# A change to a kernel

A Trainium2 kernel in raw Bass. Each change is traced through the code before it is run; then its result is given, and at the end why.

## The inputs

From the reference program:

~~~python
D_MODEL = 1024
BATCH = 1
SEQ = 256
DEPTH = 1
DEC_BATCH = 8
DEC_SEQ = 8
PAST_LEN = 2048
PAGE_SIZE = 128
N_META = 16
D_MIX = D_MODEL
C_A = D_MIX // 2
HEAD_A = 64
H_A = C_A // HEAD_A
C_B = D_MIX - C_A
CONV_W = 31
D_DECAY_LORA = 64
D_AAA_LORA = 64
D_GATE_LORA = 128
SHIFT_COLS = 3 * C_A + D_DECAY_LORA + D_AAA_LORA + D_GATE_LORA
IN_COLS = SHIFT_COLS + 2 * C_B
N_EXPERTS = 32
TOP_K = 4
D_FF = D_MODEL
SWIGLU_LIMIT = 7.0
SWIGLU_ALPHA = 1.702
MOE_BLOCK = 128
RMS_EPS = 1e-5
LN_EPS = 1e-5
GN_EPS = 64e-5
kernel_name = "rwkv7_conformer_conv_moe_hybrid_step"
~~~

The reference program's inputs, by name, type and shape:

~~~text
x_prompt: float32 [1, 256, 1024]
x_sample: float32 [8, 8, 1024]
state_wkv: float32 [1, 8, 8, 64, 64]
state_shift: float32 [1, 8, 1792]
state_conv: float32 [1, 8, 30, 512]
meta_tokens: float32 [16, 1024]
norm_mix: float32 [1, 1024]
w_in: float32 [1, 1024, 2816]
tshift_mu: float32 [1, 1792]
decay_w0: float32 [1, 512]
decay_w2: float32 [1, 64, 512]
iclr_a0: float32 [1, 512]
iclr_a2: float32 [1, 64, 512]
gate_g2: float32 [1, 128, 512]
k_k: float32 [1, 512]
k_a: float32 [1, 512]
r_k: float32 [1, 8, 64]
lnx_w: float32 [1, 512]
lnx_b: float32 [1, 512]
glu_b: float32 [1, 1024]
dw_weight: float32 [1, 31, 512]
dw_bias: float32 [1, 512]
conv_ln_w: float32 [1, 512]
conv_ln_b: float32 [1, 512]
w_out: float32 [1, 1024, 1024]
norm_ffn: float32 [1, 1024]
w_router: float32 [1, 1024, 32]
b_router: float32 [1, 32]
w_gate: float32 [1, 32, 1024, 1024]
b_gate: float32 [1, 32, 1024]
w_up: float32 [1, 32, 1024, 1024]
b_up: float32 [1, 32, 1024]
w_down: float32 [1, 32, 1024, 1024]
b_down: float32 [1, 32, 1024]
norm_final: float32 [1024]
~~~

## The kernel

This version passes the check below. Parts that the changes do not touch are left out, as marked.

~~~python
from contextlib import ExitStack
import concourse.bass as bass
from concourse import mybir
ALU = mybir.AluOpType
ACT = mybir.ActivationFunctionType
AX = mybir.AxisListType
F32 = mybir.dt.float32
BF16 = mybir.dt.bfloat16
I32 = mybir.dt.int32
U32 = mybir.dt.uint32
P = 128
DM = 1024
KC = DM // P
META, SEQ = 16, 256
NPR = META + SEQ
NSEQ, SL = 8, 8
NSA = NSEQ * SL
NT = NPR + NSA
TILES = [(0, 128), (128, 128), (256, NT - 256)]
CA, CB = 512, 512
NH, HD = 8, 64
NPAIR = NH // 2
# ... lines 23 to 36 left out
C = 64
# ... lines 38 to 42 left out
CHUNKS = [0, 64, 128, 192, 256, NPR]
LEVELS = [6, 6, 6, 6, 4, 3]
EXTP = HIST + NPR
EXTS = HIST + SL
def build(nc, a):
    ctx = ExitStack()
    with ctx:
# ... lines 50 to 62 left out
        arena = ctx.enter_context(nc.sbuf_tensor("arena", [P, arena_words], F32))
        cursor = [0]
        def shaped(v, *shape):
            if len(shape) == 2:
                return v.rearrange("p (a b) -> p a b", b=shape[1])
            if len(shape) == 3:
                return v.rearrange("p (a b c) -> p a b c", b=shape[1], c=shape[2])
            return v
        def take(*shape, dt=F32):
            n = 1
            for d in shape:
                n *= d
            words = (n + 1) // 2 if dt == BF16 else n
            v = arena[:, cursor[0]:cursor[0] + words]
            cursor[0] += words
            assert cursor[0] <= arena_words, (cursor[0], arena_words)
            if dt != F32:
                v = v.bitcast(dt)
            return shaped(v, *shape)
        def b3(ap, n):
            return ap.unsqueeze(2).broadcast_to([ap.shape[0], ap.shape[1], n])
        def b2(ap, n):
            return ap.unsqueeze(1).broadcast_to([ap.shape[0], n, ap.shape[1]])
        ident = take(P)
        ones = take(P)
# ... lines 88 to 94 stand in the diff
        rowf = take(1)
        tribf = take(P, dt=BF16)
        onesbf = take(P, dt=BF16)
        vecA = take(80)
        vecW = take(CW * 4)
        vecS = take(NSEQ * NBA)
# ... lines 101 to 110 left out
        Zc = take(NPAIR, HD)
        ZBD = take(NPAIR, P)
        mixer_start = cursor[0]
        rT, kT, vT, ldT, kkT, bT, gT, bonT, yT, zT = [take(4, NT) for _ in range(10)]
        zsBD = take(NSEQ * NPAIR, P)
# ... lines 116 to 125 left out
        def load_unit(sp, t):
            if t >= RING:
                sp.wait_ge(unit_used, t - RING + 1)
            if t < UNITS_IN:
                n = IN_ORDER[t]
                src = a["w_in"][0].rearrange("(c p) n -> p c n", p=P)[:, :, n * 256:(n + 1) * 256]
                sp.dma_start(slot(t, 256), src).then_inc(unit_landed[t % RING], 16)
            else:
                u = OUT_ORDER[t - UNITS_IN]
                src = a["w_out"][0].rearrange("(c p) n -> p c n", p=P)[:, 2 * u:2 * u + 2, :]
                sp.dma_start(slot(t, DM), src).then_inc(unit_landed[t % RING], 16)
        def wait_unit(eng, t):
            eng.wait_ge(unit_landed[t % RING], 16 * (t // RING + 1))
        def diag(ap, i):
            return ap[64 * i:64 * i + 64, :, 64 * i:64 * i + 64]
        def half(ap, i):
            return ap[64 * i:64 * i + 64]
        def chain(eng, s):
            n = [0]
            def link(ins):
                n[0] += 1
                ins.then_inc(s, 1)
                eng.wait_ge(s, n[0])
# ... lines 149 to 166 left out
        icol, irow, ixor, itmp, rowm = [yi[:, P * i:P * i + P].bitcast(I32) for i in range(5)]
# ... lines 168 to 236 left out
        with nc.Block() as block:
            @block.sync
            def _(sp):
# ... lines 240 to 302 left out
            def _(act):
# ... lines 304 to 335 left out
                for n, cb in enumerate(order):
                    wait_proj(act, n)
                    src = bank[:, n % 4, 0:NT]
# ... lines 339 to 386 left out
                nc.scalar.copy(csT[0:NSA, :], bank[0:NSA, 2, :]).then_inc(cout_copied, 1)
                for g in range(8):
                    act.wait_ge(s0_turned, g + 1)
                    src = shaped(bank[0:64, g % 2, :], 4, P)
                    for i in range(2):
                        nc.scalar.copy(zsBD[64 * i:64 * i + 64, 4 * g:4 * g + 4, 64 * i:64 * i + 64],
                                       src[:, :, 64 * i:64 * i + 64]).then_inc(s0_read, 1)
            @block.tensor
            def _(pe):
# ... lines 396 to 399 left out
                nc.tensor.transpose(bank[:, 7, 2 * P:2 * P + NSEQ * NBA], vrow[0:NSEQ * NBA, 2, :],
                                    ident[0:NSEQ * NBA, 0:NSEQ * NBA]).then_inc(rows_turned, 1)
# ... lines 402 to 449 left out
                nc.tensor.transpose(bank[0:NBA * (1 + NSEQ), 0, 0:P], lastc[:, :], ident).then_inc(last_turned, 1)
# ... lines 451 to 470 left out
            @block.vector
            def _(dve):
                link = chain(dve, dve_step)
                V = nc.vector
                dve.wait_ge(iota_done, 2)
# ... lines 476 to 482 stand in the diff
                V.tensor_copy(rowf, irow[:, 0:1])
                V.tensor_copy(slot_iota, icol[:, 0:C])
                V.tensor_copy(exp_iota, icol[:, 0:NE])
                link(V.tensor_scalar(rowm, irow, 63, None, ALU.bitwise_and))
                link(V.tensor_scalar(itmp, ixor, 63, None, ALU.bitwise_and))
                for l in range(7):
# ... lines 489 to 497 stand in the diff
                V.tensor_tensor(strict[:, 1, :], strict[:, 0, :], geq[:, 3, :], ALU.mult)
                V.tensor_tensor(incl[:, 1, :], incl[:, 0, :], geq[:, 3, :], ALU.mult)
                link(V.tensor_scalar(itmp, rowm, 3, None, ALU.logical_shift_right))
                link(V.tensor_tensor(seqrow, itmp[:, 0:NSEQ], icol[:, 0:NSEQ], ALU.is_equal))
                dve.wait_ge(x_in, 16 * 5)
# ... lines 503 to 545 left out
                for i, cb in enumerate(a_order):
                    b = i % 2
                    dst = [rT, kT, vT][cb // 4][:, cb % 4, :] if cb < 12 else lor_in[:, cb - 12, :]
# ... lines 549 to 559 left out
                for j in range(4):
                    last = V.tensor_scalar(kkT[:, j, :], kT[:, j, :], vecA[:, V_KK + j:V_KK + j + 1], None, ALU.mult)
# ... lines 562 to 570 left out
                for j in range(4):
                    last = V.tensor_scalar(tmpA[:, j, :], bT[:, j, :], vecA[:, V_KA + j:V_KA + j + 1],
# ... lines 573 to 576 left out
                for j in range(4):
                    last = V.scalar_tensor_tensor(tmpA[:, j, :], rT[:, j, :], vecA[:, V_RK + j:V_RK + j + 1],
                                                  kT[:, j, :], ALU.mult, ALU.mult)
                last.then_inc(rk_ready, 1)
                for j in range(4):
                    dve.wait_ge(rk_sum, j + 1)
                    V.tensor_tensor(bonT[:, j, :], bank[:, 4 + j, 0:NT], vT[:, j, :], ALU.mult)
        next_stage()
        cursor[0] = mixer_end
        bufs = []
# ... lines 587 to 596 stand in the diff
            b["BtBD"] = take(NPAIR, P)
# ... lines 598 to 615 stand in the diff
        Ux = shaped(flat[:, 2048:4096], NPAIR, 512)
        zso = shaped(flat[:, 4096:6144], NPAIR, 512)
        szb = bufs[1]["BtBD"]
# ... lines 619 to 638 stand in the diff
                return bank[:, 4 * q + i, :]
            with nc.Block() as block:
                @block.gpsimd
                def _(pool):
# ... lines 643 to 649 stand in the diff
                        pool.wait_ge(S["zeroed"], 1)
                    for q, c in enumerate(pair):
                        b, ts = bufs[q], CHUNKS[c]
                        for i in range(2):
                            last = T.tensor_copy(diag(b["VBD"], i), half(vT, i)[:, :, ts:ts + C])
                        last.then_inc(S["vbd_ready"], 1)
                    for q, c in enumerate(pair):
                        b, ts = bufs[q], CHUNKS[c]
                        pool.wait_ge(S["eml_ready"], c + 1)
                        for i in range(2):
                            last = T.tensor_tensor(diag(b["BtBD"], i), half(bT, i)[:, :, ts:ts + C],
                                                   half(b["emL"], i), ALU.mult)
                        last.then_inc(S["btbd_ready"], 1)
                        pool.wait_ge(S["q_ready"], c + 1)
                        for i in range(2):
                            last = T.tensor_copy(diag(b["KqBD"], i), half(b["KqR"][:, :, 0, :], i))
                        last.then_inc(S["kqbd_ready"], 1)
                    for q, c in enumerate(pair):
                        b = bufs[q]
                        pool.wait_ge(S["vtok_ready"], c + 1)
# ... lines 670 to 695 stand in the diff
                    for q, c in enumerate(pair):
                        b = bufs[q]
                        act.wait_ge(S["ld_turned"], c + 1)
                        A.copy(b["LDtok"].rearrange("p j c -> p (j c)")[0:C, :], bk(q, 0)[0:C, :])\
                            .then_inc(S["ldtok_ready"], 1)
                        act.wait_ge(S["cum_done"], c + 1)
                        A.copy(b["Lc"], shaped(bk(q, 1)[:, 0:NPAIR * C], NPAIR, C)).then_inc(S["lc_ready"], 1)
                        act.wait_ge(S["lc_ready"], c + 1)
                        A.activation(b["emL"], b["Lc"], ACT.Exp, scale=-1.0).then_inc(S["eml_ready"], 1)
                        A.activation(b["eL"], b["Lc"], ACT.Exp).then_inc(S["el_ready"], 1)
                        act.wait_ge(S["lx_ready"], c + 1)
                        A.activation(b["eLx"], b["Lx"], ACT.Exp).then_inc(S["elx_ready"], 1)
                    for q, c in enumerate(pair):
                        b = bufs[q]
                        act.wait_ge(S["v_turned"], c + 1)
                        A.copy(b["Vtok"].rearrange("p j c -> p (j c)"), bk(q, 0)).then_inc(S["vtok_ready"], 1)
                        act.wait_ge(S["k_turned"], c + 1)
# ... lines 713 to 737 stand in the diff
                        if c == 5:
                            act.wait_ge(S["sz_done"], 1)
                            A.copy(szb.rearrange("p j c -> p (j c)"), bk(q, 3)).then_inc(S["sz_read"], 1)
                            act.wait_ge(S["szt_turned"], 1)
                            src = shaped(bk(q, 0)[0:C, :], NPAIR, P)
                            for i in range(2):
# ... lines 744 to 756 stand in the diff
                    M = nc.tensor
                    for q, c in enumerate(pair):
                        b, ts = bufs[q], CHUNKS[c]
                        for j in range(NPAIR):
                            mm = M.transpose(bk(q, 0)[0:C, j * P:j * P + P], ldT[:, j, ts:ts + C], ident)
                        mm.then_inc(S["ld_turned"], 1)
                    for q, c in enumerate(pair):
# ... lines 764 to 768 left out
                        mm.then_inc(S["cum_done"], 1)
# ... lines 770 to 773 left out
                    for q, c in enumerate(pair):
# ... lines 775 to 779 left out
                        pe.wait_ge(S["btbd_ready"], c + 1)
# ... lines 781 to 783 left out
                    for q, c in enumerate(pair):
# ... lines 785 to 787 left out
                        for j in range(NPAIR):
                            mm = M.matmul(bk(q, 1)[:, j * P:j * P + P], b["KtBD"][:, j, :],
                                          b["KqR"][:, j, :, :], start=True, stop=True)
                        mm.then_inc(S["sk_done"], 1)
                        pe.wait_ge(S["ktok_ready"], c + 1)
                        for j in range(NPAIR):
                            mm = M.matmul(bk(q, 2)[:, j * P:j * P + P], b["BtBD"][:, j, :],
                                          b["KqR"][:, j, :, :], start=True, stop=True)
# ... lines 796 to 912 stand in the diff
                    dve.wait_ge(S["zeroed"], 1)
                    for q, c in enumerate(pair):
                        b, ts = bufs[q], CHUNKS[c]
                        dve.wait_ge(S["lc_ready"], c + 1)
                        V.tensor_tensor(b["Lx"], b["Lc"], ldT[:, :, ts:ts + C], ALU.subtract)\
                            .then_inc(S["lx_ready"], 1)
                        dve.wait_ge(S["eml_ready"], c + 1)
                        for i in range(2):
                            last = V.tensor_tensor(diag(b["KtBD"], i), half(kT, i)[:, :, ts:ts + C],
                                                   half(b["emL"], i), ALU.mult)
                        last.then_inc(S["ktbd_ready"], 1)
                        dve.wait_ge(S["elx_ready"], c + 1)
                        V.tensor_tensor(b["KqR"][:, :, 0, :], kkT[:, :, ts:ts + C], b["eLx"], ALU.mult)\
                            .then_inc(S["q_ready"], 1)
                        V.tensor_tensor(b["KqR"][:, :, 1, :], rT[:, :, ts:ts + C], b["eL"], ALU.mult)\
# ... lines 928 to 930 left out
                        V.tensor_scalar(b["Btok"].rearrange("p j c -> p (j c)"), bk(q, 3), own, None, ALU.mult)\
                            .then_inc(S["btok_ready"], 1)
                    for q, c in enumerate(pair):
                        b, w = bufs[q], int(c == 5)
                        dve.wait_ge(S["sk_done"], c + 1)
                        dve.wait_ge(S["v_turned"], c + 1)
                        src = shaped(bk(q, 1), NPAIR, P)
                        for i in range(2):
                            V.tensor_tensor(diag(b["AkT"], i), half(src[:, :, 0:C], i),
                                            b2(half(strict[:, w, :], i), NPAIR), ALU.mult)
# ... lines 941 to 965 stand in the diff
                        if c < 5:
                            V.tensor_copy(b["Wc"], shaped(bk(q, 0)[:, 0:NPAIR * C], NPAIR, C))\
                                .then_inc(S["wc_ready"], 1)
                            dve.wait_ge(S["z_done"], c + 1)
# ... lines 970 to 980 stand in the diff
                                            ALU.add).then_inc(S["wc_ready"], 1)
                            dve.wait_ge(S["un_ready"], 6)
                            for j in range(NPAIR):
                                V.tensor_tensor(shaped(Ux[:, j, :], NSEQ, HD), b2(b["Un"][:, j, :], NSEQ),
                                                b3(seqrow, HD), ALU.mult).then_inc(S["ux_ready"], 1)
                            dve.wait_ge(S["y_done"], 6)
                            V.tensor_tensor(yT[:, :, NPR:NT], shaped(bk(q, 1)[:, 0:NPAIR * C], NPAIR, C),
                                            szb[:, :, C:P], ALU.add).then_inc(S["sy_read"], 1)
                            zs = zsBD.rearrange("p (s j) v -> p s j v", j=NPAIR)
                            for j, bi in enumerate((0, 3, 2, 1)):
                                dve.wait_ge(S["zs_done"], j + 1)
                                zn = shaped(zso[:, j, :], NSEQ, HD)
                                for i in range(2):
                                    last = V.tensor_tensor(
                                        half(zn, i), half(shaped(bk(q, bi), NSEQ, HD), i),
                                        zs[64 * i:64 * i + 64, :, j, 64 * i:64 * i + 64], ALU.add)
                                last.then_inc(S["state_sum"], 1)
                                dve.wait_ge(S["state_sum"], 6 + j)
                                V.tensor_tensor(zn, zn, b3(b["eL"][:, j, SL - 1:C:SL], HD), ALU.mult)\
                                    .then_inc(S["zso_ready"], 1)
# ... lines 1001 to 1077 left out
        def load_expert_unit(sp, it, n, experts):
            w, h, u = UNITS[n]
            src = (down_src if w == "w_down" else gate_src)(a[w], experts[h], u)
# ... lines 1081 to 1091 left out
        with nc.Block() as block:
            @block.sync
            def _(sp):
# ... lines 1095 to 1133 left out
            def _(pool):
# ... lines 1135 to 1493 left out
                    V.tensor_scalar(t1, bank[:, 0, :], LIMIT, None, ALU.min).then_inc(F["t1_ready"], 1)
# ... lines 1495 to 1565 left out
~~~

## The check

Each version is built for the chip and then run in the instruction-level simulator with its race detector on. The run must end, and the outputs must be finite and agree with the reference within bounds. A version can fail by a data race, a semaphore race, a deadlock, NaN or inf, wrong values, a read of memory that it has not written, or a refusal by the build. The simulator fills memory that was never written with NaN and refuses most reads of bytes that still belong to an earlier tile.

## Change 1, to the kernel above

~~~diff
--- before.py
+++ after.py
@@ -88,7 +88,7 @@
         headones = take(P)
         strict = take(2, C)
         incl = take(2, C)
-        level0 = take(P)
+        identc = take(C)
         level = take(6, C)
         seqrow = take(NSEQ)
         row16 = take(2)
@@ -476,7 +476,6 @@
                 link(V.tensor_tensor(ixor, icol, irow, ALU.bitwise_xor))
                 V.tensor_scalar(ident, ixor, 0.0, None, ALU.is_equal)
                 V.tensor_scalar(headones, ixor, 64.0, None, ALU.is_lt)
-                V.tensor_scalar(level0, ixor, 1.0, None, ALU.is_equal)
                 link(V.memset(ones, 1.0))
                 V.memset(onesbf, 1.0).then_inc(consts_done, 1)
                 V.tensor_tensor(tribf, irow, icol, ALU.is_lt)
@@ -489,9 +488,11 @@
                     last = V.tensor_scalar(geq[:, l, :], itmp[:, 0:C], float(2 ** l), None, ALU.is_ge)
                 V.tensor_tensor(strict[:, 0, :], rowm[:, 0:C], icol[:, 0:C], ALU.is_lt)
                 V.tensor_tensor(incl[:, 0, :], rowm[:, 0:C], icol[:, 0:C], ALU.is_le)
+                V.tensor_tensor(identc, rowm[:, 0:C], icol[:, 0:C], ALU.is_equal)
                 V.tensor_scalar(row16[:, 0:1], rowm[:, 0:1], 16.0, None, ALU.is_lt)
                 link(V.memset(row16[:, 1:2], 1.0))
                 link(V.tensor_tensor(level[:, :, :], geq[:, 0:6, :], geq[:, 1:7, :], ALU.subtract))
+                link(V.tensor_tensor(level[:, :, :], level[:, :, :], b2(strict[:, 0, :], 6), ALU.mult))
                 link(V.tensor_scalar(itmp, irow, NE - 1, None, ALU.bitwise_and))
                 V.tensor_tensor(expert_row, itmp[:, 0:NE], icol[:, 0:NE], ALU.is_equal)
                 link(V.tensor_scalar(geq[:, 3, :], geq[:, 3, :], -1.0, 1.0, ALU.mult, ALU.add))
@@ -587,10 +588,10 @@
         for q in range(2):
             b = {}
             b["X"] = take(NPAIR, P)
-            b["T"] = take(NPAIR, C)
-            b["Yc"] = take(NPAIR, C)
+            b["A"] = take(NPAIR, C)
+            b["n"] = [take(NPAIR, C) for _ in range(2)]
             b["tmp"] = take(NPAIR, C)
-            b["Wc"] = take(NPAIR, C)
+            b["nraw"] = take(NPAIR, C)
             b["eL"] = take(NPAIR, C)
             b["KqR"] = take(NPAIR, 2, C)
             b["KtBD"] = take(NPAIR, P)
@@ -598,18 +599,18 @@
             b["KqBD"] = take(NPAIR, P)
             b["AkT"] = take(NPAIR, P)
             b["M1T"] = take(NPAIR, C)
-            b["AbT"] = take(NPAIR, P)
             b["M2T"] = take(NPAIR, C)
             b["Ktok"] = take(NPAIR, P)
             b["Btok"] = take(NPAIR, P)
             b["Vtok"] = take(NPAIR, P)
             b["Vc"] = take(NPAIR, C)
             b["Un"] = take(NPAIR, C)
-            b["LDtok"] = b["X"]
-            b["Lc"], b["Lx"] = b["T"], b["Yc"]
-            b["emL"], b["eLx"] = b["tmp"], b["Wc"]
+            b["LDtok"] = b["Btok"]
+            b["Lc"], b["Lx"] = b["A"], b["n"][1]
+            b["emL"], b["eLx"], b["Wc"] = b["tmp"], b["n"][0], b["n"][0]
             b["VBD"] = b["AkT"]
-            b["UnBD"] = b["KtBD"]
+            b["AT"] = b["UnBD"] = b["KtBD"]
+            b["E"] = b["BtBD"]
             bufs.append(b)
         flat = arena[:, mixer_start:mixer_start + 6 * 4 * NT]
         Vx = shaped(flat[:, 0:2048], NPAIR, 512)
@@ -619,20 +620,22 @@
         names = ["zeroed", "ld_turned", "ldtok_ready", "cum_done", "lc_ready", "lx_ready", "el_ready", "eml_ready",
                  "elx_ready", "ktbd_ready", "btbd_ready", "vbd_ready", "q_ready", "kqr_ready", "kqbd_ready",
                  "k_turned", "b_turned", "v_turned", "ktok_ready", "btok_ready", "vtok_ready", "vc_ready",
-                 "sk_done", "sb_done", "sk_read", "sb_read", "x1_ready", "x1_turned", "t1_ready",
-                 "nt_done", "yc_ready", "tnt_done", "t_ready", "t_turned", "x_ready",
-                 "w_done", "wc_ready", "u_done", "un_ready", "unbd_ready", "z_done", "z_ready", "zbd_ready",
+                 "sk_done", "sb_done", "sk_read", "sb_read", "n0_ready", "n0_turned", "nraw_ready", "a0_ready",
+                 "at0_ready", "nl_ready", "an_done", "e_ready", "atn_done", "at_ready", "an2_done", "a_ready",
+                 "x_ready",
+                 "w_done", "wc_ready", "u_done", "un_ready", "unbd_ready", "z_done", "z_ready", "zbd_used",
+                 "zbd_ready",
                  "y_done", "y_read", "sz_done", "sz_read", "szt_turned", "szt_ready",
-                 "vx_ready", "ux_ready", "zs_done", "zso_ready", "scan_step", "pick_ready", "state_sum", "sy_read"]
+                 "vx_ready", "ux_ready", "zs_done", "zso_ready", "state_sum", "sy_read"]
         S = {n: lsem("scan_" + n) for n in names}
         groups = [(0, 1), (2, 3), (4, 5)]
         plan = {g: [(l, q) for l in range(1, 6) for q in range(2) if l < LEVELS[groups[g][q]]] for g in range(3)}
-        number, final, n = {}, {}, 0
+        number, inner = {}, {}
         for g in range(3):
             for l, q in plan[g]:
-                number[(g, l, q)] = n
-                n += 1
-                final[groups[g][q]] = n
+                number[(g, l, q)] = len(number)
+                if l < LEVELS[groups[g][q]] - 1:
+                    inner[(g, l, q)] = len(inner)
         def scan_block(g):
             pair = groups[g]
             def bk(q, i):
@@ -643,7 +646,7 @@
                     T = nc.gpsimd
                     if g == 0:
                         for q in range(2):
-                            for nm in ("KtBD", "BtBD", "KqBD", "AkT", "AbT"):
+                            for nm in ("X", "KtBD", "BtBD", "KqBD", "AkT"):
                                 T.memset(bufs[q][nm][:, :, :], 0.0)
                         T.memset(Zc[:, :, :], 0.0)
                         T.memset(ZBD[:, :, :], 0.0).then_inc(S["zeroed"], 1)
@@ -670,26 +673,20 @@
                         for i in range(2):
                             last = T.tensor_copy(half(b["Vc"], i), diag(b["Vtok"], i))
                         last.then_inc(S["vc_ready"], 1)
-                    for q, c in enumerate(pair):
-                        b = bufs[q]
-                        if c == 5:
-                            pool.wait_ge(S["vc_ready"], 6)
-                            pool.wait_ge(S["kqbd_ready"], 6)
-                            pool.wait_ge(S["zbd_ready"], 5)
-                            for j in range(NPAIR):
-                                T.tensor_tensor(shaped(Vx[:, j, :], NSEQ, HD), b2(b["Vc"][:, j, :], NSEQ),
-                                                b3(seqrow, HD), ALU.mult).then_inc(S["vx_ready"], 1)
-                            pool.wait_ge(S["vx_ready"], NPAIR)
-                        pool.wait_ge(S["un_ready"], c + 1)
-                        for i in range(2):
-                            last = T.tensor_copy(diag(b["UnBD"], i), half(b["Un"], i))
-                        last.then_inc(S["unbd_ready"], 1)
-                        if c < 5:
-                            pool.wait_ge(S["z_ready"], c + 1)
-                            pool.wait_ge(S["y_done"], c + 1)
-                            for i in range(2):
-                                last = T.tensor_copy(diag(ZBD, i), half(Zc, i))
-                            last.then_inc(S["zbd_ready"], 1)
+                    for l, q in plan[g]:
+                        b, m = bufs[q], number[(g, l, q)]
+                        if l == 1:
+                            pool.wait_ge(S["nraw_ready"], pair[q] + 1)
+                            pool.wait_ge(S["vc_ready"], pair[1] + 1)
+                        if l >= 3:
+                            pool.wait_ge(S["an_done"], number[(g, l - 2, q)] + 1)
+                        T.tensor_tensor(b["n"][l % 2], b["nraw"], b2(level[:, l, :], NPAIR), ALU.mult)\
+                            .then_inc(S["nl_ready"], 1)
+                    if pair[1] == 5:
+                        b = bufs[1]
+                        for j in range(NPAIR):
+                            T.tensor_tensor(shaped(Vx[:, j, :], NSEQ, HD), b2(b["Vc"][:, j, :], NSEQ),
+                                            b3(seqrow, HD), ALU.mult).then_inc(S["vx_ready"], 1)
                 @block.scalar
                 def _(act):
                     A = nc.scalar
@@ -713,25 +710,20 @@
                         own = row16[:, 0:1] if c == 4 else row16[:, 1:2]
                         A.activation(b["Ktok"].rearrange("p j c -> p (j c)"), bk(q, 2), ACT.Identity, scale=own)\
                             .then_inc(S["ktok_ready"], 1)
-                    for q, c in enumerate(pair):
-                        b = bufs[q]
-                        act.wait_ge(S["x1_turned"], c + 1)
-                        src = shaped(bk(q, 3), NPAIR, P)
-                        for i in range(2):
-                            last = A.copy(half(b["T"], i), diag(src, i))
-                        last.then_inc(S["t1_ready"], 1)
-                    for l in range(1, 6):
-                        qs = [q for q in range(2) if l < LEVELS[pair[q]]]
-                        for q in qs:
-                            b, m = bufs[q], number[(g, l, q)]
-                            act.wait_ge(S["nt_done"], m + 1)
-                            A.copy(b["Yc"], shaped(bk(q, 0)[:, 0:NPAIR * C], NPAIR, C)).then_inc(S["yc_ready"], 1)
-                        for q in qs:
-                            b, m = bufs[q], number[(g, l, q)]
-                            act.wait_ge(S["t_turned"], m + 1)
+                    for l, q in plan[g]:
+                        b, m = bufs[q], number[(g, l, q)]
+                        if (g, l, q) in inner:
+                            act.wait_ge(S["atn_done"], inner[(g, l, q)] + 1)
                             src = shaped(bk(q, 2)[0:C, :], NPAIR, P)
                             for i in range(2):
-                                last = A.copy(diag(b["X"], i), src[:, :, 64 * i:64 * i + 64])
+                                last = A.copy(diag(b["AT"], i), src[:, :, 64 * i:64 * i + 64])
+                            last.then_inc(S["at_ready"], 1)
+                            act.wait_ge(S["an2_done"], m + 1)
+                            A.copy(b["A"], shaped(bk(q, 1)[:, 0:NPAIR * C], NPAIR, C)).then_inc(S["a_ready"], 1)
+                        else:
+                            act.wait_ge(S["an2_done"], m + 1)
+                            for i in range(2):
+                                last = A.copy(diag(b["X"], i), half(shaped(bk(q, 1)[:, 0:NPAIR * C], NPAIR, C), i))
                             last.then_inc(S["x_ready"], 1)
                     for q, c in enumerate(pair):
                         b, ts = bufs[q], CHUNKS[c]
@@ -744,13 +736,17 @@
                                 last = A.copy(half(b["tmp"], i), src[:, :, 64 * i:64 * i + 64])
                             last.then_inc(S["szt_ready"], 1)
                         act.wait_ge(S["u_done"], c + 1)
-                        A.activation(b["Un"], shaped(bk(q, 2 if c == 5 else 1)[:, 0:NPAIR * C], NPAIR, C),
-                                     ACT.Identity, scale=-1.0).then_inc(S["un_ready"], 1)
-                        if c < 5:
-                            n_own = min(C, NPR - ts)
-                            act.wait_ge(S["y_done"], c + 1)
-                            A.copy(yT[:, :, ts:ts + n_own],
-                                   shaped(bk(q, 3)[:, 0:NPAIR * C], NPAIR, C)[:, :, 0:n_own])\
+                        u = shaped(bk(q, 2 if c == 5 else 1)[:, 0:NPAIR * C], NPAIR, C)
+                        A.activation(b["Un"], u, ACT.Identity, scale=-1.0).then_inc(S["un_ready"], 1)
+                        for i in range(2):
+                            last = A.activation(diag(b["UnBD"], i), half(u, i), ACT.Identity, scale=-1.0)
+                        last.then_inc(S["unbd_ready"], 1)
+                        done = ([(q - 1, c - 1)] if q == 1 and c - 1 < 5 else []) + ([(q, c)] if q == 1 and c < 5 else [])
+                        for yq, yc in done:
+                            n_own = min(C, NPR - CHUNKS[yc])
+                            act.wait_ge(S["y_done"], yc + 1)
+                            A.copy(yT[:, :, CHUNKS[yc]:CHUNKS[yc] + n_own],
+                                   shaped(bk(yq, 3)[:, 0:NPAIR * C], NPAIR, C)[:, :, 0:n_own])\
                                 .then_inc(S["y_read"], 1)
                 @block.tensor
                 def _(pe):
@@ -796,117 +792,134 @@
                         mm.then_inc(S["sb_done"], 1)
                     for q, c in enumerate(pair):
                         b = bufs[q]
-                        pe.wait_ge(S["x1_ready"], c + 1)
+                        pe.wait_ge(S["n0_ready"], c + 1)
                         pe.wait_ge(S["btok_ready"], c + 1)
                         for j in range(NPAIR):
-                            mm = M.transpose(bk(q, 3)[:, j * P:j * P + P], b["X"][:, j, :], ident)
-                        mm.then_inc(S["x1_turned"], 1)
+                            mm = M.transpose(bk(q, 3)[0:C, j * P:j * P + P], b["tmp"][:, j, :], ident)
+                        mm.then_inc(S["n0_turned"], 1)
                     for l in range(1, 6):
                         qs = [q for q in range(2) if l < LEVELS[pair[q]]]
                         for q in qs:
                             b, m = bufs[q], number[(g, l, q)]
+                            pe.wait_ge(S["nl_ready"], m + 1)
                             if l == 1:
-                                pe.wait_ge(S["t1_ready"], pair[q] + 1)
+                                pe.wait_ge(S["at0_ready"], pair[q] + 1)
                                 pe.wait_ge(S["vtok_ready"], pair[q] + 1)
+                            else:
+                                pe.wait_ge(S["at_ready"], inner[(g, l - 1, q)] + 1)
+                            for j in range(NPAIR):
+                                mm = M.matmul(bk(q, 0)[0:C, j * P:j * P + P], b["n"][l % 2][:, j, :],
+                                              b["AT"][:, j, :], start=True, stop=True)
+                            mm.then_inc(S["an_done"], 1)
+                        for q in qs:
+                            b, m = bufs[q], number[(g, l, q)]
+                            pe.wait_ge(S["e_ready"], m + 1)
+                            if l == 1:
+                                pe.wait_ge(S["a0_ready"], pair[q] + 1)
                                 pe.wait_ge(S["sb_read"], pair[q] + 1)
                                 pe.wait_ge(S["sk_read"], pair[q] + 1)
+                            else:
+                                pe.wait_ge(S["a_ready"], inner[(g, l - 1, q)] + 1)
+                            if (g, l, q) in inner:
+                                for j in range(NPAIR):
+                                    mm = M.matmul(bk(q, 2)[0:C, j * P:j * P + P], b["A"][:, j, :],
+                                                  b["E"][:, j, :], start=True, stop=True)
+                                mm.then_inc(S["atn_done"], 1)
                             for j in range(NPAIR):
-                                mm = M.matmul(bk(q, 0)[:, j * C:j * C + C], b["AbT"][:, j, :], b["T"][:, j, :],
+                                mm = M.matmul(bk(q, 1)[:, j * C:j * C + C], b["E"][:, j, :], b["A"][:, j, :],
                                               start=True, stop=True)
-                            mm.then_inc(S["nt_done"], 1)
-                        for q in qs:
-                            b, m = bufs[q], number[(g, l, q)]
-                            pe.wait_ge(S["yc_ready"], m + 1)
-                            if l > 1:
-                                pe.wait_ge(S["x_ready"], number[(g, l - 1, q)] + 1)
-                            for j in range(NPAIR):
-                                mm = M.matmul(bk(q, 1)[:, j * C:j * C + C], b["X"][:, j, :], b["Yc"][:, j, :],
-                                              start=True, stop=True)
-                            mm.then_inc(S["tnt_done"], 1)
-                        for q in qs:
-                            b, m = bufs[q], number[(g, l, q)]
-                            pe.wait_ge(S["t_ready"], m + 1)
-                            for j in range(NPAIR):
-                                mm = M.transpose(bk(q, 2)[0:C, j * P:j * P + P], b["T"][:, j, :], ident)
-                            mm.then_inc(S["t_turned"], 1)
-                    for q, c in enumerate(pair):
+                            mm.then_inc(S["an2_done"], 1)
+                    def y_part(q, lhs, rhs, start, stop):
+                        for j in range(NPAIR):
+                            mm = M.matmul(bk(q, 3)[:, j * C:j * C + C], lhs[:, j, :], rhs[:, j, :],
+                                          start=(start and j == 0), stop=(stop and j == NPAIR - 1))
+                        return mm
+                    def finish_y(q, c):
+                        pe.wait_ge(S["unbd_ready"], c + 1)
+                        y_part(q, bufs[q]["UnBD"], bufs[q]["M2T"], start=False, stop=True).then_inc(S["y_done"], 1)
+                    prompt = [(q, c) for q, c in enumerate(pair) if c < 5]
+                    for q, c in prompt:
+                        b = bufs[q]
+                        pe.wait_ge(S["vc_ready"], c + 1)
+                        if (g, LEVELS[c] - 2, q) in inner:
+                            pe.wait_ge(S["at_ready"], inner[(g, LEVELS[c] - 2, q)] + 1)
+                        for j in range(NPAIR):
+                            M.matmul(bk(q, 0)[:, j * C:j * C + C], b["AkT"][:, j, :], b["Vc"][:, j, :],
+                                     start=(j == 0), stop=False)
+                        for j in range(NPAIR):
+                            M.matmul(bk(q, 2)[:, j * C:j * C + C], b["Ktok"][:, j, :], b["Vc"][:, j, :],
+                                     start=(j == 0), stop=False)
+                    for q, c in prompt:
                         b = bufs[q]
                         pe.wait_ge(S["kqbd_ready"], c + 1)
-                        pe.wait_ge(S["vc_ready"], c + 1)
-                        pe.wait_ge(S["sk_read"], c + 1)
-                        if c < 5:
-                            if c == 0:
-                                pe.wait_ge(S["zeroed"], 1)
-                            else:
-                                pe.wait_ge(S["z_ready"], c)
-                            for j in range(NPAIR):
-                                M.matmul(bk(q, 0)[:, j * C:j * C + C], b["KqBD"][:, j, :], Zc[:, j, :],
-                                         start=True, stop=False)
-                                mm = M.matmul(bk(q, 0)[:, j * C:j * C + C], b["AkT"][:, j, :], b["Vc"][:, j, :],
-                                              start=False, stop=True)
-                            mm.then_inc(S["w_done"], 1)
-                            pe.wait_ge(S["x_ready"], final[c])
-                            pe.wait_ge(S["wc_ready"], c + 1)
-                            for j in range(NPAIR):
-                                mm = M.matmul(bk(q, 1)[:, j * C:j * C + C], b["X"][:, j, :], b["Wc"][:, j, :],
-                                              start=True, stop=True)
-                            mm.then_inc(S["u_done"], 1)
-                            pe.wait_ge(S["btok_ready"], c + 1)
-                            pe.wait_ge(S["un_ready"], c + 1)
-                            for j in range(NPAIR):
-                                M.matmul(bk(q, 2)[:, j * C:j * C + C], b["Ktok"][:, j, :], b["Vc"][:, j, :],
-                                         start=True, stop=False)
-                                mm = M.matmul(bk(q, 2)[:, j * C:j * C + C], b["Btok"][:, j, :], b["Un"][:, j, :],
-                                              start=False, stop=True)
-                            mm.then_inc(S["z_done"], 1)
-                            pe.wait_ge(S["unbd_ready"], c + 1)
-                            if c > 0:
-                                pe.wait_ge(S["zbd_ready"], c)
-                            for j in range(NPAIR):
-                                o = bk(q, 3)[:, j * C:j * C + C]
-                                M.matmul(o, ZBD[:, j, :], b["KqR"][:, j, 1, :], start=True, stop=False)
-                                M.matmul(o, b["Vtok"][:, j, :], b["M1T"][:, j, :], start=False, stop=False)
-                                mm = M.matmul(o, b["UnBD"][:, j, :], b["M2T"][:, j, :], start=False, stop=True)
-                            mm.then_inc(S["y_done"], 1)
+                        if c == 0:
+                            pe.wait_ge(S["zeroed"], 1)
                         else:
-                            o = shaped(bk(q, 3), NPAIR * 2, C)
-                            for j in range(NPAIR):
-                                for s in range(NSEQ):
-                                    mm = M.matmul(o[:, 2 * j:2 * j + 2, SL * s:SL * s + SL],
-                                                  zsBD[:, NPAIR * s + j, :],
-                                                  b["KqR"][:, j, :, SL * s:SL * s + SL], start=True, stop=True)
-                            mm.then_inc(S["sz_done"], 1)
-                            pe.wait_ge(S["x_ready"], final[c])
-                            for j in range(NPAIR):
-                                mm = M.matmul(bk(q, 1)[:, j * C:j * C + C], b["AkT"][:, j, :], b["Vc"][:, j, :],
-                                              start=True, stop=True)
-                            mm.then_inc(S["w_done"], 1)
-                            pe.wait_ge(S["sz_read"], 1)
-                            for j in range(NPAIR):
-                                mm = M.transpose(bk(q, 0)[0:C, j * P:j * P + P], szb[:, j, 0:C], ident)
-                            mm.then_inc(S["szt_turned"], 1)
-                            pe.wait_ge(S["wc_ready"], c + 1)
-                            for j in range(NPAIR):
-                                mm = M.matmul(bk(q, 2)[:, j * C:j * C + C], b["X"][:, j, :], b["Wc"][:, j, :],
-                                              start=True, stop=True)
-                            mm.then_inc(S["u_done"], 1)
-                            pe.wait_ge(S["unbd_ready"], c + 1)
-                            for j in range(NPAIR):
-                                o = bk(q, 1)[:, j * C:j * C + C]
-                                M.matmul(o, b["Vtok"][:, j, :], b["M1T"][:, j, :], start=True, stop=False)
-                                mm = M.matmul(o, b["UnBD"][:, j, :], b["M2T"][:, j, :], start=False, stop=True)
-                            mm.then_inc(S["y_done"], 1)
-                            pe.wait_ge(S["btok_ready"], c + 1)
-                            for j, i in enumerate((0, 3, 2, 1)):
-                                pe.wait_ge(S["vx_ready"], j + 1)
-                                pe.wait_ge(S["ux_ready"], j + 1)
-                                if i == 0:
-                                    pe.wait_ge(S["szt_ready"], 1)
-                                if i == 1:
-                                    pe.wait_ge(S["sy_read"], 1)
-                                M.matmul(bk(q, i), b["Ktok"][:, j, :], Vx[:, j, :], start=True, stop=False)
-                                M.matmul(bk(q, i), b["Btok"][:, j, :], Ux[:, j, :], start=False, stop=True)\
-                                    .then_inc(S["zs_done"], 1)
+                            pe.wait_ge(S["z_ready"], c)
+                        for j in range(NPAIR):
+                            mm = M.matmul(bk(q, 0)[:, j * C:j * C + C], b["KqBD"][:, j, :], Zc[:, j, :],
+                                          start=False, stop=(j == NPAIR - 1))
+                        mm.then_inc(S["w_done"], 1)
+                        if q == 1:
+                            finish_y(0, c - 1)
+                        y_part(q, b["Vtok"], b["M1T"], start=True, stop=False)
+                        pe.wait_ge(S["x_ready"], c + 1)
+                        pe.wait_ge(S["wc_ready"], c + 1)
+                        for j in range(NPAIR):
+                            mm = M.matmul(bk(q, 1)[:, j * C:j * C + C], b["X"][:, j, :], b["Wc"][:, j, :],
+                                          start=True, stop=True)
+                        mm.then_inc(S["u_done"], 1)
+                        if c > 0:
+                            pe.wait_ge(S["zbd_ready"], c)
+                        y_part(q, ZBD, b["KqR"][:, :, 1, :], start=False, stop=False).then_inc(S["zbd_used"], 1)
+                        pe.wait_ge(S["un_ready"], c + 1)
+                        for j in range(NPAIR):
+                            mm = M.matmul(bk(q, 2)[:, j * C:j * C + C], b["Btok"][:, j, :], b["Un"][:, j, :],
+                                          start=False, stop=(j == NPAIR - 1))
+                        mm.then_inc(S["z_done"], 1)
+                    finish_y(*prompt[-1])
+                    if pair[1] == 5:
+                        q, c, b = 1, 5, bufs[1]
+                        pe.wait_ge(S["kqbd_ready"], 6)
+                        pe.wait_ge(S["vc_ready"], 6)
+                        o = shaped(bk(q, 3), NPAIR * 2, C)
+                        for j in range(NPAIR):
+                            for s in range(NSEQ):
+                                mm = M.matmul(o[:, 2 * j:2 * j + 2, SL * s:SL * s + SL],
+                                              zsBD[:, NPAIR * s + j, :],
+                                              b["KqR"][:, j, :, SL * s:SL * s + SL], start=True, stop=True)
+                        mm.then_inc(S["sz_done"], 1)
+                        pe.wait_ge(S["x_ready"], c + 1)
+                        for j in range(NPAIR):
+                            mm = M.matmul(bk(q, 1)[:, j * C:j * C + C], b["AkT"][:, j, :], b["Vc"][:, j, :],
+                                          start=True, stop=True)
+                        mm.then_inc(S["w_done"], 1)
+                        pe.wait_ge(S["sz_read"], 1)
+                        for j in range(NPAIR):
+                            mm = M.transpose(bk(q, 0)[0:C, j * P:j * P + P], szb[:, j, 0:C], ident)
+                        mm.then_inc(S["szt_turned"], 1)
+                        pe.wait_ge(S["wc_ready"], c + 1)
+                        for j in range(NPAIR):
+                            mm = M.matmul(bk(q, 2)[:, j * C:j * C + C], b["X"][:, j, :], b["Wc"][:, j, :],
+                                          start=True, stop=True)
+                        mm.then_inc(S["u_done"], 1)
+                        pe.wait_ge(S["unbd_ready"], c + 1)
+                        for j in range(NPAIR):
+                            o = bk(q, 1)[:, j * C:j * C + C]
+                            M.matmul(o, b["Vtok"][:, j, :], b["M1T"][:, j, :], start=True, stop=False)
+                            mm = M.matmul(o, b["UnBD"][:, j, :], b["M2T"][:, j, :], start=False, stop=True)
+                        mm.then_inc(S["y_done"], 1)
+                        pe.wait_ge(S["btok_ready"], c + 1)
+                        for j, i in enumerate((0, 3, 2, 1)):
+                            pe.wait_ge(S["vx_ready"], j + 1)
+                            pe.wait_ge(S["ux_ready"], j + 1)
+                            if i == 0:
+                                pe.wait_ge(S["szt_ready"], 1)
+                            if i == 1:
+                                pe.wait_ge(S["sy_read"], 1)
+                            M.matmul(bk(q, i), b["Ktok"][:, j, :], Vx[:, j, :], start=True, stop=False)
+                            M.matmul(bk(q, i), b["Btok"][:, j, :], Ux[:, j, :], start=False, stop=True)\
+                                .then_inc(S["zs_done"], 1)
                 @block.vector
                 def _(dve):
                     V = nc.vector
@@ -941,25 +954,29 @@
                         V.tensor_tensor(b["M1T"], src[:, :, C:P], b2(incl[:, w, :], NPAIR), ALU.mult)\
                             .then_inc(S["sk_read"], 1)
                         dve.wait_ge(S["sb_done"], c + 1)
+                        dve.wait_ge(S["btbd_ready"], c + 1)
                         src = shaped(bk(q, 2), NPAIR, P)
-                        for i in range(2):
-                            V.tensor_tensor(diag(b["AbT"], i), half(src[:, :, 0:C], i),
-                                            b2(half(strict[:, w, :], i), NPAIR), ALU.mult)
+                        V.tensor_tensor(b["tmp"], src[:, :, 0:C], b2(level[:, 0, :], NPAIR), ALU.mult)\
+                            .then_inc(S["n0_ready"], 1)
+                        V.tensor_copy(b["nraw"], src[:, :, 0:C]).then_inc(S["nraw_ready"], 1)
                         V.tensor_tensor(b["M2T"], src[:, :, C:P], b2(incl[:, w, :], NPAIR), ALU.mult)\
                             .then_inc(S["sb_read"], 1)
-                        dve.wait_ge(S["sb_read"], c + 1)
-                        dve.wait_ge(S["cum_done"], c + 1)
-                        V.tensor_tensor(b["X"], b["AbT"], b2(level0, NPAIR), ALU.mult).then_inc(S["pick_ready"], 1)
-                        dve.wait_ge(S["pick_ready"], c + 1)
-                        V.tensor_tensor(b["X"], b2(ident, NPAIR), b["X"], ALU.subtract)\
-                            .then_inc(S["x1_ready"], 1)
+                        dve.wait_ge(S["n0_ready"], c + 1)
+                        V.tensor_tensor(b["A"], b2(identc, NPAIR), b["tmp"], ALU.subtract)\
+                            .then_inc(S["a0_ready"], 1)
+                    def identity_minus(dst, src):
+                        src = shaped(src[0:C, :], NPAIR, P)
+                        for i in range(2):
+                            last = V.tensor_tensor(diag(dst, i), b2(ident[0:C, 0:C], NPAIR),
+                                                   src[:, :, 64 * i:64 * i + 64], ALU.subtract)
+                        return last
+                    for q, c in enumerate(pair):
+                        dve.wait_ge(S["n0_turned"], c + 1)
+                        identity_minus(bufs[q]["AT"], bk(q, 3)).then_inc(S["at0_ready"], 1)
                     for l, q in plan[g]:
-                        b, m = bufs[q], number[(g, l, q)]
-                        dve.wait_ge(S["tnt_done"], m + 1)
-                        V.tensor_tensor(b["tmp"], shaped(bk(q, 1)[:, 0:NPAIR * C], NPAIR, C),
-                                        b2(level[:, l, :], NPAIR), ALU.mult).then_inc(S["scan_step"], 1)
-                        dve.wait_ge(S["scan_step"], m + 1)
-                        V.tensor_tensor(b["T"], b["T"], b["tmp"], ALU.subtract).then_inc(S["t_ready"], 1)
+                        m = number[(g, l, q)]
+                        dve.wait_ge(S["an_done"], m + 1)
+                        identity_minus(bufs[q]["E"], bk(q, 0)).then_inc(S["e_ready"], 1)
                     for q, c in enumerate(pair):
                         b, ts = bufs[q], CHUNKS[c]
                         dve.wait_ge(S["w_done"], c + 1)
@@ -970,11 +987,13 @@
                             V.tensor_tensor(b["tmp"], Zc, shaped(bk(q, 2)[:, 0:NPAIR * C], NPAIR, C), ALU.add)\
                                 .then_inc(S["state_sum"], 1)
                             end = min(C, NPR - ts) - 1
+                            g_end = b["eL"][:, :, end:end + 1].broadcast_to([P, NPAIR, C])
                             dve.wait_ge(S["state_sum"], c + 1)
-                            if c > 0:
-                                dve.wait_ge(S["zbd_ready"], c)
-                            V.tensor_tensor(Zc, b["tmp"], b["eL"][:, :, end:end + 1].broadcast_to([P, NPAIR, C]),
-                                            ALU.mult).then_inc(S["z_ready"], 1)
+                            V.tensor_tensor(Zc, b["tmp"], g_end, ALU.mult).then_inc(S["z_ready"], 1)
+                            dve.wait_ge(S["zbd_used"], c + 1)
+                            for i in range(2):
+                                last = V.tensor_tensor(diag(ZBD, i), half(b["tmp"], i), half(g_end, i), ALU.mult)
+                            last.then_inc(S["zbd_ready"], 1)
                         else:
                             dve.wait_ge(S["szt_ready"], 1)
                             V.tensor_tensor(b["Wc"], shaped(bk(q, 1)[:, 0:NPAIR * C], NPAIR, C), b["tmp"],
~~~

### Trace

**Step 1. The hunks.**
- 88: `level0` (P words) becomes `identc` (C words).
- 476: the `level0` write goes.
- 489: `identc` is written; `level` is multiplied by `strict[:, 0, :]` under `link`.
- 587 and 598: new `A`, `n[0..1]`, `nraw`; `T`, `Yc`, `AbT` go. Aliases: `LDtok=Btok`, `Lc=A`, `Lx=n[1]`, `eLx=Wc=n[0]`, `emL=tmp`, `AT=UnBD=KtBD`, `E=BtBD` (also `szb` for q=1).
- 619: semaphore names; dict `inner`.
- 643: `X` is zeroed instead of `AbT`.
- 670: GpSimd writes `n[l % 2]` and `Vx`; the `UnBD` and `ZBD` copies leave it.
- 713: ScalarE reads banks 2 and 1 into `AT`, `A`, `X`.
- 744: ScalarE writes `UnBD`; the `yT` copies move to q=1.
- 796: TensorE levels and tail are rewritten over banks 0 to 3.
- 941: VectorE writes `tmp`, `nraw`, `A`, `AT`, `E`.
- 970: VectorE writes `ZBD` after `zbd_used`.

**Step 2. Space and constants.** Words per buffer, before: `T`, `Yc`, `tmp`, `Wc` 4×256 plus `AbT` 512 = 1536. After: `A`, two `n`, `tmp`, `nraw` = 1280. The arena shrinks. `strict[:, 0, :]` is written before `link(V.memset(row16...))`, and `level` is linked before the multiply, so both reads follow a wait.

**Step 3. Numbering.** g=0: `number` 0 to 9, `inner` 0 to 7. g=1: 10 to 19, `inner` 8 to 15. g=2 (LEVELS 4, 3): plan (1,0),(1,1),(2,0),(2,1),(3,0), numbers 20 to 24; `inner` holds (1,0)=16, (1,1)=17, (2,0)=18. `nl_ready`, `an_done`, `e_ready` and `an2_done` count in plan order on one engine each. `at_ready`, `a_ready` and `atn_done` count in `inner` order.

Does `x_ready` follow chunk order? In g=2 the final levels come as (2,1), which is c=5, then (3,0), which is c=4. Increment 5 belongs to c=5 and increment 6 to c=4.

**Step 4. The wait for c=4.** TensorE runs `pe.wait_ge(S["x_ready"], c + 1)`, value 5, then a matmul that reads `bufs[0]["X"]` and writes `bk(0, 1)`. Value 5 is met by the copy of `bufs[1]["X"]`. The copy for c=4 is `A.copy(diag(b["X"], i), half(shaped(bk(q, 1)...` after `an2_done >= 25`. It reads bank 1 and writes `bufs[0]["X"]`.

Does another wait cover it? Between `an2_done` 25 and that matmul, TensorE waits on these:
- `vc_ready` 5 and `kqbd_ready` 5, from GpSimd, raised earlier.
- `at_ready` 19, from ScalarE step (2,0), which precedes the (3,0) copy.
- `z_ready` 4, from the previous group.
- `wc_ready` 5, from VectorE, after `w_done` 5 and `e_ready` 25.

None comes from ScalarE at or after the (3,0) copy. `un_ready` 5 comes after `u_done`, which is too late. The old `final[c]` gave c=4 the count 25; the new code drops that mapping. The read of `X` and the write of bank 1 are unordered against ScalarE's write of `X` and read of bank 1. The Trainium skill, "PSUM — Partial Sum Buffer", states that two engines on one bank and quadrant at once raise a collision and are not arbitrated. This is a data race in g=2 on every schedule.

**Step 5. An earlier fault in g=0: GpSimd's `n` writes.** At l=1 GpSimd overwrites `Lx` after `nraw_ready`. That follows `sb_done`, whose matmul reads `KqR`, built after `elx_ready`, so ScalarE's read of `Lx` is done. At l=2 there is no new wait, and `n[0]` is `eLx`, read by the `q_ready` instruction, which GpSimd already waited on. For l≥3 `an_done` of l−2 covers TensorE's read. `Wc` is written after `w_done`, which follows every level matmul. All four are ordered.

**Step 6. VectorE's new writes.**
- `tmp` is `emL`: GpSimd's read is closed by the new `btbd_ready` wait. The `KtBD` read precedes `sk_done`.
- `A` is `Lc`: its readers lie behind `eml_ready`, `elx_ready` and `lx_ready`. No wait on `el_ready` is printed, but `eLx` is the later ScalarE instruction.
- `A` reads `tmp` after `n0_ready`.
- `AT` and `E` overwrite `KtBD` and `BtBD` after `n0_turned` and `an_done`, later than the score matmuls. The Trainium skill, "TensorE: Matmul & The Clock Gate", states that matmuls complete in program order.
- `identity_minus` has one SBUF input at partition 0 and one PSUM input. The output at partition 64 is not an input, so no two SBUF inputs start apart.
- `LDtok=Btok`: the `Btok` write follows a wait in lines left out.

**Step 7. Banks in the levels, q=0.** Bank 3 is transposed into after `btok_ready`. Bank 0 at l=1 follows `vtok_ready`; at l=2 TensorE has already waited `e_ready` of l=1. Bank 2 at l=2 follows `at_ready` 1, and bank 1 follows `a_ready` 1. ScalarE overwrites `AT` after `atn_done`, and `A` after `an2_done`. VectorE overwrites `E` at l=2 after `an_done`, which is behind l=1's matmuls. No gap shows. In g=0 and g=1 both chunks end at l=5 in order q=0, q=1, so `x_ready` 1, 2, 3, 4 match c+1.

**Step 8. Accumulation in the tail.** `start=(j == 0)` clears the bank's bits once. j=1..3 overwrite disjoint columns on clear bits, and the later `start=False` matmuls add. Banks 0, 2 and 3 take no other `start=True` while a group is open. This is the idiom that works for groups sharing a bank.

**Step 9. `X`, `ZBD`, `szb`.**
- `X` no longer aliases `LDtok`, so its zero off-diagonal blocks survive. Only the diagonals are written.
- `ZBD` is written after `zbd_used` c+1 and read after `zbd_ready` c.
- ScalarE overwrites `szb` after `sz_done`, behind (2,1)'s matmuls.
- For c=5, `x_ready >= 6` implies both copies, so that wait is safe.

**Step 10. Cycles.** For c=0, TensorE raises `w_done`, VectorE `wc_ready`, TensorE `u_done` and `zbd_used`, ScalarE `un_ready`, TensorE `z_done`. For c=1, `z_ready` 1 and `unbd_ready` 1 are both reachable. In g=2 `y_done` 5 is raised before `sz_done`. No cycle appears.

**Step 11. `Vx` and the removed waits.** The removed block took `kqbd_ready` 6, `zbd_ready` 5 and `vx_ready` with it. `Vx` is words 0 to 2047 of `flat`, which is `rT` (1344 words) and part of `kT`. GpSimd waited `nraw_ready` 6, behind VectorE's reads of `rT` and `kT`, so those reads are done. The sample `sz` matmul into `bk(1, 3)` follows the wait on `at0_ready` 6.

**Step 12. Weighing.** Groups 0 and 1 trace clean. The first certain fault is step 4: in g=2 the `x_ready` order is inverted, and c=4's matmul is unordered with ScalarE's copy from bank 1 into `X`. All `x_ready` increments come from ScalarE in fixed order, so the wait at 5 is met by one definite increment, and a semaphore race ranks lower. Wrong values would come only after the race. The forecast is a data race.

Verdict before the run: it fails with a data race (chance of passing: 6 in 100).

### Result

The version failed with a data race.

~~~text
RaceCondition: Single-core race (core 0)
READ(arena) without proper synchronization with prior op WRITE(arena) which is Activation instruction #246, but this READ is only synchronized with Activation instructions through #245.
Prior Instruction I-2598 : ACT TensorCopy wait:S[scan_an2_done]>=25 out=[dt.float32@arena_set+21885:[[36800, 64], [128, 4], [1, 64]]] in=[dt.float32@bank_set+512:[[4096, 64], [1, 256]]] 
Current Instruction I-2799 :  PE Matmult wait:S[scan_wc_ready]>=5 out=[dt.float32@bank_set+512:[[4096, 128], [1, 64]]] in=[dt.float32@arena_set+22653:[[36800, 128], [1, 64]], dt.float32@arena_set+21885:[[36800, 128], [1, 128]]] start_tensor_calc=True stop_tensor_calc=True tile_size=(128, 128) tile_position=(0, 0) 
~~~

## Trying a fix

Step 4 found this fault. Activation instruction #246 is I-2598, the copy for c=4 into `bufs[0]["X"]` after `scan_an2_done` 25; I-2799, the Matmult waiting on `scan_wc_ready` 5, is c=4's `u_done` product. Its `x_ready` wait at 5 reaches only #245, the copy for c=5.

~~~diff
--- before.py
+++ after.py
@@ -631,5 +631,5 @@
         groups = [(0, 1), (2, 3), (4, 5)]
         plan = {g: [(l, q) for l in range(1, 6) for q in range(2) if l < LEVELS[groups[g][q]]] for g in range(3)}
-        number, inner = {}, {}
+        number, inner, final = {}, {}, {}
         for g in range(3):
             for l, q in plan[g]:
@@ -637,4 +637,6 @@
                 if l < LEVELS[groups[g][q]] - 1:
                     inner[(g, l, q)] = len(inner)
+                else:
+                    final[groups[g][q]] = len(final) + 1
         def scan_block(g):
             pair = groups[g]
@@ -864,5 +866,5 @@
                             finish_y(0, c - 1)
                         y_part(q, b["Vtok"], b["M1T"], start=True, stop=False)
-                        pe.wait_ge(S["x_ready"], c + 1)
+                        pe.wait_ge(S["x_ready"], final[c])
                         pe.wait_ge(S["wc_ready"], c + 1)
                         for j in range(NPAIR):
@@ -890,5 +892,5 @@
                                               b["KqR"][:, j, :, SL * s:SL * s + SL], start=True, stop=True)
                         mm.then_inc(S["sz_done"], 1)
-                        pe.wait_ge(S["x_ready"], c + 1)
+                        pe.wait_ge(S["x_ready"], final[c])
                         for j in range(NPAIR):
                             mm = M.matmul(bk(q, 1)[:, j * C:j * C + C], b["AkT"][:, j, :], b["Vc"][:, j, :],
~~~

`final` takes each chunk's place in plan order: 1, 2, 3, 4, then 6 for c=4 and 5 for c=5. The c=4 matmul then follows the copy into `X` and the read of bank 1. ScalarE reaches increment 6 after `an2_done` 25, raised before the tail, so no cycle arises. The c=5 wait at 5 suffices for its own copy. The risk left is a second fault behind this one, in left-out lines or in the values. Chance of passing: 85 in 100.

The patched version passed the check.

The patched version passes, which confirms the count in plan order. It was not run on a chip. The patch cures the fault and adds no unneeded order: chunk 4 waits for its own copies, and nothing of the change is given up. The edit at c=5 adds no order, since TensorE has by then waited for 6, and no run tested it alone. The printed code shows no other place to mend.

## Why change 1 failed

The code sets the rule: `x_ready` counts finished chunks in plan order, and unequal `LEVELS` can make that differ from chunk order. Before the change, `final[c]` was built from the plan.

A chip is exposed too. The Trainium skill, "Trainium Architecture — The Big Picture", states that engines synchronize only through semaphores, so a late copy leaves the matmul reading chunk 2's `X`; overlap on bank 1 is step 4's collision.

The trace in hindsight. Steps 3 and 4 decided it, and both hold: the inverted order of the increments, then the list of waits that fail to cover the (3,0) copy.

The message reports the `X` pair. Step 4's second pair, on bank 1, is not reported; the wait on `final[c]` orders it in the patched version.

Steps 5 and 6 rested on TensorE and VectorE waits in left-out lines, step 6 also on ScalarE's order for `eL`, and step 11 on the left-out lines holding no other late read of `rT` or `kT`. The patched version keeps those places unchanged and passes, which settles them for the simulator only.

To carry over. When a wait names a count on a semaphore that one engine raises for several chunks, list the increments in that engine's program order, and check that the count waited for is no lower than the place of the increment that the waiting chunk needs.
